# A change to a kernel

A Trainium2 kernel in raw Bass. Each change is traced through the code before it is run; then its result is given, and at the end why.

## The inputs

From the reference program:

~~~python
D_MODEL = 1024
BATCH = 1
SEQ = 1024
DEPTH = 1
CHUNK = 64
GDN_HEADS = 4
GDN_DK = 128
GDN_DV = 128
GDN_CONV = 4
SWA_Q_HEADS = 8
SWA_KV_HEADS = 2
SWA_HEAD_DIM = 64
WINDOW = 128
WIN_CHUNKS = WINDOW // CHUNK
D_MIX = GDN_HEADS * GDN_DV + SWA_Q_HEADS * SWA_HEAD_DIM
GDN_QKV = 2 * GDN_HEADS * GDN_DK + GDN_HEADS * GDN_DV
GDN_Z = GDN_HEADS * GDN_DV
SWA_Q = SWA_Q_HEADS * SWA_HEAD_DIM
SWA_KV = SWA_KV_HEADS * SWA_HEAD_DIM
D_PROJ = GDN_QKV + GDN_Z + 2 * GDN_HEADS + SWA_Q + 2 * SWA_KV
N_GROUPS = 4
EXPERTS_PER_GROUP = 4
N_EXPERTS = N_GROUPS * EXPERTS_PER_GROUP
TOP_K = 2
D_EXPERT = 256
EPS = 1e-6
kernel_name = "hybrid_gdn_swa_sink_hier_moe"
_drawn_inputs = setup_inputs
def setup_inputs(seed: int = 0) -> dict:
    key = jax.random.key(seed)
    ks = jax.random.split(key, 20)
    f32 = jnp.float32
    nrm = lambda k, shape, s: jax.random.normal(k, shape, f32) * s
    dt = jnp.exp(jax.random.uniform(ks[4], (DEPTH, GDN_HEADS), f32, np.log(1e-3), np.log(1e-1)))
    return {
        "x": jax.random.normal(ks[0], (BATCH, SEQ, D_MODEL), f32),
        "attn_norm_g": 1.0 + nrm(ks[1], (DEPTH, D_MODEL), 0.02),
        "w_in": nrm(ks[2], (DEPTH, D_MODEL, D_PROJ), D_MODEL ** -0.5),
        "conv_w": nrm(ks[3], (DEPTH, GDN_CONV, GDN_QKV), GDN_CONV ** -0.5),
        "gdn_a_log": jnp.log(jax.random.uniform(ks[5], (DEPTH, GDN_HEADS), f32, 1.0, 16.0)),
        "gdn_dt_bias": dt + jnp.log(-jnp.expm1(-dt)),
        "gdn_out_norm_g": 1.0 + nrm(ks[6], (DEPTH, GDN_DV), 0.02),
        "swa_q_norm_g": 1.0 + nrm(ks[7], (DEPTH, SWA_HEAD_DIM), 0.02),
        "swa_k_norm_g": 1.0 + nrm(ks[8], (DEPTH, SWA_HEAD_DIM), 0.02),
        "swa_sinks": nrm(ks[9], (DEPTH, SWA_Q_HEADS), 0.5),
        "w_out": nrm(ks[10], (DEPTH, D_MIX, D_MODEL), D_MIX ** -0.5),
        "ffn_norm_g": 1.0 + nrm(ks[11], (DEPTH, D_MODEL), 0.02),
        "w_group": nrm(ks[12], (DEPTH, D_MODEL, N_GROUPS), D_MODEL ** -0.5),
        "b_group": nrm(ks[13], (DEPTH, N_GROUPS), 0.01),
        "w_expert": nrm(ks[14], (DEPTH, D_MODEL, N_EXPERTS), D_MODEL ** -0.5),
        "b_expert": nrm(ks[15], (DEPTH, N_EXPERTS), 0.01),
        "w_gate_up": nrm(ks[16], (DEPTH, N_EXPERTS, D_MODEL, 2 * D_EXPERT), D_MODEL ** -0.5),
        "w_down": nrm(ks[17], (DEPTH, N_EXPERTS, D_EXPERT, D_MODEL), D_EXPERT ** -0.5),
    }
def setup_inputs(seed=0):
    import zlib
    import numpy as np
    out = dict(_drawn_inputs(seed))
    spreads = {}
    factors = {'attn_norm_g': 2.721,
     'gdn_out_norm_g': 13.13,
     'swa_q_norm_g': 8.0,
     'swa_k_norm_g': 8.0,
     'swa_sinks': 8.0,
     'b_group': 64.0,
     'b_expert': 64.0,
     'ffn_norm_g': 8.0}
    for name, (base, spread) in spreads.items():
        noise = np.random.default_rng([zlib.crc32(name.encode()), seed]).standard_normal(out[name].shape)
        drawn = base * np.exp(spread * noise) if base else spread * noise
        out[name] = __import__('jax').numpy.asarray(drawn.astype(out[name].dtype))
    for name, factor in factors.items():
        out[name] = (out[name] * factor).astype(out[name].dtype)
    return out
~~~

## The kernel

This version passes the check below. Parts that the changes do not touch are left out, as marked.

~~~python
from collections import namedtuple
from contextlib import ExitStack
import numpy as np
import concourse.bass as bass
from concourse import mybir
F32 = mybir.dt.float32
I32 = mybir.dt.int32
ALU = mybir.AluOpType
ACT = mybir.ActivationFunctionType
AX_X = mybir.AxisListType.X
P = 128
EPS = 1e-6
D = 1024
T = 1024
NT = T // P
KD = D // P
# ... lines 17 to 21 left out
CH = 64
# ... lines 23 to 32 left out
GROUPS, EPG, NE, DE = 4, 4, 16, 256
NL = GROUPS + NE
TOPK = 2
RANKS = T // P
SPILL = 12
RING = 4
AHEAD = NT - 2
IN, OUT = 3, 3
HIN, HOUT = 4, 4
ORDER = [EPG * (i % GROUPS) + i // GROUPS for i in range(NE)]
LEVELS = [2, 4, 8, 16, 32, 64]
LO, HI = HALVES = slice(0, CH), slice(CH, 2 * CH)
# ... lines 45 to 48 left out
def build(nc, x, attn_norm_g, w_in, conv_w, a_log, dt_bias, out_norm_g, q_norm_g, k_norm_g, sinks,
          w_out, ffn_norm_g, b_group, b_expert, w_router, w_gate_up, w_down, out, dbg=None):
    with ExitStack() as ctx:
# ... lines 52 to 59 left out
        eye = sb("eye", [CH])
        ones = sb("ones", [P])
# ... lines 62 to 65 left out
        gain2 = sb("gain2", [KD])
# ... lines 67 to 96 left out
        X = sb("X", [H, P])
        Y = sb("Y", [H, P])
        Xd, Yd, a10T = X[:, :, 0:CH], Y[:, :, 0:CH], Y[0:CH, :, CH:P]
        V_S = sb("V_S", [2 * H, P])
        V, S = V_S[:, 0:H, :], V_S[:, H:2 * H, :]
# ... lines 102 to 107 left out
        free = w_sb[:, :, :].rearrange("p k n -> p (k n)")
# ... lines 109 to 119 left out
        ring = [(part(KD, 2 * DE), part(DE // P, D)) for _ in range(RING - 1)]
# ... lines 121 to 125 left out
        cum = part(NT, NE)
        rank = part(AHEAD, NE)
        rank_of, expert_of, mod_of, comb_of, gate_of = [part(TOPK, NT) for _ in range(5)]
        past_ranks = part(TOPK, NT, RANKS)
        prefer, iota_e, steps_f = part(GROUPS), part(NE), part(RANKS)
        iota_i = part(P).bitcast(I32)
        iota_f, row_f = part(P), part(TOPK, NT)
        over = part(NE, RANKS - 2)
# ... lines 134 to 137 left out
        full_f, powers, half_f = part(NE + 1), part(NE + 1), part(NE)
        full, third = part(1).bitcast(I32), part(1).bitcast(I32)
        gate_h, in_row, same = part(2 * NE), part(1), part(2, P)
        table = part(2, P)
# ... lines 142 to 157 left out
        hgT = flat(ctmp)[:, 0:D].rearrange("p (k n) -> p k n", n=P)
# ... lines 159 to 163 left out
        gluT = [Y[:, 2 * b:2 * b + 2, :] for b in range(2)]
        gluT_half = [flat(ctmp)[:, D + c * P:D + c * P + P].rearrange("p (k n) -> p k n", n=CH) for c in range(2)]
        sums = [flat(gsz), qkn[:, 0:8, :].rearrange("p h n -> p (h n)")]
        sel_eq, sel_in = [flat(t)[:, 0:4 * P].rearrange("p (j n) -> p j n", j=4) for t in (V, S)]
        hot_mod = [flat(ci)[:, u * P:(u + 1) * P] for u in range(12)] + [left[:, u * P:(u + 1) * P] for u in range(4)]
        hot_row = [pqkv[:, u * P:(u + 1) * P] for u in range(12)] + [left[:, u * P:(u + 1) * P] for u in range(4, 8)]
        hot_gate = ([xt[:, u * P:(u + 1) * P] for u in range(8)] + [flat(hT)[:, u * P:(u + 1) * P] for u in range(8)])
        n_gu = KD * 2 * DE
        ring.append((flat(wo_sb)[:, 0:n_gu].rearrange("p (k n) -> p k n", k=KD),
                     flat(wo_sb)[:, n_gu:n_gu + 2 * D].rearrange("p (k n) -> p k n", k=2)))
        yT, hT2, r, o, o2 = pT, pT, vt, X, Y
        pm = [ctx.enter_context(nc.psum_tensor(f"pm{i}", [P, 512], F32)) for i in range(8)]
        def heads(bank, n=P):
            return bank[:, 0:4 * n].rearrange("p (h n) -> p h n", h=4)
        def wide(ap4, n=P):
            return ap4.unsqueeze(2).broadcast_to([P, ap4.shape[1], n])
# ... lines 180 to 182 left out
        F = sems("ssx_ready h_scaled h_turned hT_ready chunk_done chunk_copied halo_ready conv_step"
# ... lines 184 to 191 left out
        R = sems("iotas route_step exp_in exp_out picks counts hots gate_hots rows_summed gates_summed rows_ready halves_ready"
                 " table_ready ready texp_ready spill_ready", "route_")
        A = sems("exp_in exp_out picks ranked rank_ready hots", "ahead_")
        M = sems("turned hT_ready gu_done summed combined tanh_ready glu_step gluT_ready down_done y_ready", "slots_")
# ... lines 196 to 203 left out
        def nth(i, c=0):
            return 3 * i + c + 1 if i < NE else 2 * NE + i + 1
        def rows_copied(i, c=0):
            return 4 * i + c + 2 if i < NE else 2 * NE + 2 * i + 2
        def product(i, part):
            return 4 * i + (2, 3, 4, 1)[part] if i < NE else 2 * NE + 2 * i + part + 1
# ... lines 210 to 215 stand in the diff
        def run_tiles(start, front, body, late, eng):
            start(0)
            front(0)
            body(0, 1, None, 2)
# ... lines 220 to 225 left out
        def _(sp):
            sp.dma_start(xt[:, :], x[0, 0:P, :]).then_inc(L.x_loaded, 16)
            def load_w(c):
                c0, n = CHUNKS[c]
                sp.dma_start(w_sb[:, :, c0:c0 + n],
                             w_in[0, :, c0:c0 + n].rearrange("(k p) n -> p k n", p=P)).then_inc(w_loaded[c], 16)
            load_w(0)
            def load_rest(t):
# ... lines 234 to 238 left out
                sp.dma_start(wo_sb[:, :, :], w_out[0].rearrange("(k p) n -> p k n", p=P)).then_inc(wo_loaded, 16)
            def load_x(t):
                if later(t):
                    sp.wait_ge(F.h_turned, t)
                    sp.dma_start(xt[:, :], x[0, bass.ts(t, P), :]).then_inc(L.x_loaded, 16)
            def load_gate_up(i):
                if i >= RING:
                    sp.wait_ge(M.gu_done, nth(i - RING, 2))
                sp.dma_start(ring[i % RING][0],
                             w_gate_up[0, ORDER[i]].rearrange("(k p) n -> p k n", p=P)).then_inc(w1_loaded[i % RING], 16)
            def load_down(i):
                if i >= RING:
                    sp.wait_ge(M.down_done, product(i - RING, FIRST))
                sp.dma_start(ring[i % RING][1],
                             w_down[0, ORDER[i]].rearrange("(k p) n -> p k n", p=P)).then_inc(w2_loaded[i % RING], 16)
            def store(t):
                sp.wait_ge(B.xm_ready, 2 * t + 2)
                sp.dma_start(out[0, bass.ts(t, P), :], xr).then_inc(L.mid_stored, 16)
                sp.wait_ge(B.hm_ready, t + 1)
                sp.dma_start(h_mid[bass.ts(t, P), :], y_mix[:, :]).then_inc(L.mid_stored, 16)
            def body(t, nx, pv, nn):
                if nn is not None:
                    load_x(nn)
                if nx is None:
                    sp.wait_ge(F.chunk_done, 6 * NT)
# ... lines 264 to 268 left out
                sp.wait_ge(B.p_turned, t + 1)
                if nx is None:
                    sp.wait_ge(L.mid_stored, 32 * t)
                    sp.wait_ge(B.hm_turned, 2 * t)
                sp.dma_start(xr, x[0, bass.ts(t, P), :]).then_inc(L.xr_loaded, 16)
            run_tiles(lambda t: None, load_rest, body, store, sp)
            sp.wait_ge(B.out_done, 2 * NT)
            load_gate_up(RING - 1)
            load_down(RING - 1)
# ... lines 278 to 290 stand in the diff
                    e = sp.value_load(texp[0:1, j:j + 1], min_val=0, max_val=NE - 1)
                    sp.wait_ge(M.gu_done, nth(NE + j) - 1)
                    sp.dma_start(ring[0][0], w_gate_up[0, bass.ds(e, 1)].rearrange("o (k p) n -> p (o k) n", p=P)
                                 ).then_inc(w1_loaded[0], 16)
                    sp.wait_ge(M.down_done, product(NE + j, LEFT) - 1)
                    sp.dma_start(ring[0][1], w_down[0, bass.ds(e, 1)].rearrange("o (k p) n -> p (o k) n", p=P)
                                 ).then_inc(w2_loaded[0], 16)
                for i in range(NE + SPILL - OUT, NE + SPILL):
                    sp.wait_ge(y_moved[i % OUT], 32 * uses(i, OUT))
        @block.tensor
        def _(pe):
            def mm(o_, l_, r_, start=True, stop=True):
                return pe.matmul(o_, lhsT=l_, rhs=r_, start=start, stop=stop, skip_group_check=True)
            def turn(o_, in_):
                return pe.transpose(o_, in_, ident[:, :])
            picks = both_picks.rearrange("p t g e -> p (t g e)")
            cums = cum.rearrange("p t e -> p (t e)")
# ... lines 308 to 314 left out
            def project(t, c, ks=range(KD)):
                c0, n = CHUNKS[c]
                if ks[0] == 0:
                    if c < 2:
                        pe.wait_ge(F.hT_ready, 2 * t + 2)
# ... lines 320 to 363 left out
            def rank_ahead():
                n = AHEAD * NE
                pe.wait_ge(F.chunk_copied, 6 * NT)
                pe.wait_ge(A.picks, 1)
                mm(pm[1][:, 0:n], upper_strict[:, :], picks[:, 0:n], True, False)
                mm(pm[1][:, 0:n], ones[:, :], cums[:, 0:n], False, True).then_inc(A.ranked, 1)
            def rows_ahead():
                for c in range(TOPK):
                    for t in range(AHEAD):
                        u = c * NT + t
                        pe.wait_ge(A.hots, c * AHEAD + t + 1)
# ... lines 375 to 393 left out
            def body(t, nx, pv, nn):
# ... lines 395 to 453 left out
                for l in range(n):
# ... lines 455 to 496 left out
                    elif l == 3:
                        ahead(3, range(4, KD))
                        ahead(4, range(0, 2))
                    elif l == 4:
                        ahead(4, range(2, KD))
                    elif l == 5:
# ... lines 503 to 510 left out
                    if l < n - 1:
                        for h in range(H):
                            for c in HALVES:
                                if l < n - 2 or c == LO:
                                    ins = mm(pm[2][c, h * CH:(h + 1) * CH], XTd[c, h, :], Yd[c, h, :])
# ... lines 516 to 521 left out
                    for h in range(H):
                        if l < n - 1:
                            for c in HALVES:
                                ins = mm(pm[5][c, h * CH:(h + 1) * CH], Yd[c, h, :], XTd[c, h, :])
                        else:
                            ins = mm(pm[5][LO, h * CH:(h + 1) * CH], Yd[HI, h, :], XT[HI, h, CH:P])
                    ins.then_inc(B.zt_done, 1)
                    if l == 2:
# ... lines 530 to 532 left out
                        for g in range(GRP):
                            for kv, half in ((0, 0), (1, 1), (0, 1), (1, 0)):
# ... lines 535 to 537 left out
                                ins = mm(pm[6 + kv][half * CH:(half + 1) * CH, g * P:(g + 1) * P],
                                         qT[kv * DH:(kv + 1) * DH, g, half * CH:(half + 1) * CH], keys)
# ... lines 540 to 542 left out
                for h in range(QH):
                    kv, g = h // GRP, h % GRP
                    for half in range(2):
                        ins = mm(pm[6 + kv][half * CH:(half + 1) * CH, g * (DH + 1):(g + 1) * (DH + 1)],
                                 pT[:, h, half * CH:(half + 1) * CH], vWin[:, half, kv, :])
# ... lines 548 to 569 left out
            n = (NT - AHEAD) * NE
            before = cum[:, AHEAD:AHEAD + 1, :].broadcast_to([P, NT - AHEAD, NE])
            pe.wait_ge(R.picks, 1)
            pe.wait_ge(A.rank_ready, 1)
            mm(pm[1][:, 0:n], upper_strict[:, :], picks[:, AHEAD * NE:], True, False)
            for t in range(AHEAD, NT - 1):
                mm(pm[1][:, (t + 1 - AHEAD) * NE:n], ones[:, :], both_picks[:, t:t + 1].rearrange("p t g e -> p t (g e)")
                   .broadcast_to([P, NT - 1 - t, NE]), False, False)
            mm(pm[1][:, 0:n], ones[:, :], before, False, True).then_inc(R.counts, 1)
            for t in range(AHEAD, NT):
                mm(pm[2][:, 0:NE], ones[:, :], picks[:, t * NE:(t + 1) * NE], t == AHEAD, False)
            mm(pm[2][:, 0:NE], ones[:, :], cum[:, AHEAD, :], False, True).then_inc(R.counts, 1)
            late_hots = [c * NT + t for c in range(TOPK) for t in range(AHEAD, NT)]
            pe.wait_ge(R.hots, 1)
            for u in late_hots:
                ins = mm(pm[0][:, 0:P], hot_mod[u], hot_row[u], False, u == late_hots[-1])
            ins.then_inc(R.rows_summed, 1)
            pe.wait_ge(R.rows_ready, 1)
            for c in range(2):
                ins = mm(pm[4][:, c * NE:(c + 1) * NE], same[:, c, :], table[:, 0, NE:2 * NE])
            ins.then_inc(R.rows_summed, 1)
# ... lines 591 to 625 stand in the diff
                pe.wait_ge(w1_loaded[w], 16 * n + 16)
                pe.wait_ge(M.hT_ready, rows_copied(i))
                if i > 1:
                    pe.wait_ge(M.gluT_ready, nth(i - 2))
                    pe.wait_ge(M.y_ready, added(min(i, NE + 1) - 2, SECOND))
                for c in range(2 * DE // P):
                    for k in range(KD):
# ... lines 633 to 656 stand in the diff
                    pe.wait_ge(w2_loaded[w], 16 * m + 16)
# ... lines 658 to 667 stand in the diff
                bank = (pm[5], pm[2 + i % 2])[c]
                pe.wait_ge(w2_loaded[w], 16 * m + 16)
                pe.wait_ge(M.gluT_ready, nth(i, c + 1))
                if i and c == 0:
                    pe.wait_ge(M.y_ready, added(i - 1, FIRST))
                if i == 0 and c == 0:
                    pe.wait_ge(R.table_ready, 1)
                def products():
                    for k in range(DE // P):
                        for n, half in enumerate(HALVES):
                            ins = mm(bank[half, :], gluT_half[c][:, k, :], ring[w][1][:, k, n * 512:(n + 1) * 512], k == 0, k == 1)
                    return ins
                if_filled(i, c, bank, products, M.down_done)
            turn_rows(0)
            for i in range(NE + 1):
# ... lines 683 to 709 stand in the diff
                    gate_up(i)
                    down(i, 0)
                    down(i, 1)
        @block.scalar
        def _(act):
# ... lines 715 to 718 left out
            def copy_chunk(t, c):
                c0, n = CHUNKS[c]
                act.wait_ge(F.chunk_done, 6 * t + c + 1)
                if c < 3:
                    if c == 0:
                        act.wait_ge(F.halo_ready, t + 1)
                    act.activation(ci[:, H * c:H * c + H, HALO:HALO + P], heads(pm[BANK[c]]),
# ... lines 726 to 775 left out
            def copy_yT(t):
                act.wait_ge(B.y_turned, t + 1)
                act.activation(yT[:, 0:4, :], heads(pm[6]), ACT.Copy)
                act.activation(yT[:, 4:8, :], heads(pm[7]), ACT.Copy).then_inc(B.yT_ready, 1)
# ... lines 780 to 782 left out
            def late(t):
                act.wait_ge(B.y_turned, t + 1)
                act.activation(yT[:, 4:8, :], heads(pm[7]), ACT.Copy).then_inc(B.yT_ready, 1)
                act.wait_ge(B.y_turned, t + 2)
                act.activation(yT[:, 0:4, :], heads(pm[2]), ACT.Copy).then_inc(B.yT_ready, 1)
# ... lines 788 to 790 left out
            def body(t, nx, pv, nn):
# ... lines 792 to 799 left out
                act.activation(vt[:, :, :], heads(pm[3]), ACT.Copy).then_inc(B.vt_ready, 1)
# ... lines 801 to 811 left out
                act.activation(Xd, heads(pm[2], CH), ACT.Copy).then_inc(B.x0_copied, 1)
                for l in range(len(LEVELS)):
                    act.wait_ge(B.y_done, 6 * t + l + 1)
                    rows_ = HI if l == len(LEVELS) - 1 else slice(0, P)
                    act.activation(Yd[rows_], heads(pm[3], CH)[rows_], ACT.Copy).then_inc(B.y_copied, 1)
# ... lines 817 to 819 left out
                    if l == 2:
                        act.wait_ge(B.swa_turned, t + 1)
                        act.activation(qT[:, :, :], heads(pm[6]), ACT.Copy).then_inc(B.qT_ready, 1)
# ... lines 823 to 840 left out
                act.activation(pT[:, 4:8, :], heads(pm[7]), ACT.Copy).then_inc(B.pT_ready, 1)
                ahead(5)
                if nx is None:
                    act.wait_ge(A.exp_in, 1)
                    act.activation(ex[:, 0:AHEAD, :], ex[:, 0:AHEAD, :], ACT.Exp).then_inc(A.exp_out, 1)
# ... lines 846 to 873 left out
            act.activation(ex[:, AHEAD:NT, :], ex[:, AHEAD:NT, :], ACT.Exp).then_inc(R.exp_out, 1)
            def gate_tanh(i):
                act.wait_ge(M.gu_done, nth(i))
                if i:
                    act.wait_ge(M.gluT_ready, nth(i - 1))
                act.activation(tnh, pm[2 + i % 2][:, 0:DE], ACT.Tanh, scale=0.5).then_inc(M.tanh_ready, 1)
            def copy_sums(i, c):
                act.wait_ge(M.gu_done, nth(i, c + 1))
                if i:
                    act.wait_ge(M.combined, 2 * i + c - 1)
                act.activation(sums[c], pm[6 + c][:, :], ACT.Copy).then_inc(M.summed, 1)
            def half_tanh(i, c):
                act.wait_ge(M.combined, 2 * i + c + 1)
                if i:
                    act.wait_ge(M.gluT_ready, nth(i - 1, c + 1))
                act.activation(tnh_half[c], pm[6 + c][:, 0:P], ACT.Tanh, scale=0.5).then_inc(M.tanh_ready, 1)
            act.wait_ge(R.ready, 1)
            spilled = act.value_load(full[0:1, 0:1], min_val=0, max_val=2 ** (NE + 1) - 1)
# ... lines 892 to 901 left out
        def _(v):
            def stepper(sem, t, per):
                count = [0]
                def step(ins):
                    count[0] += 1
                    ins.then_inc(sem, 1)
                    v.wait_ge(sem, per * t + count[0])
# ... lines 909 to 918 left out
            def over_last(ap2, n):
                return ap2.unsqueeze(len(ap2.shape)).broadcast_to(list(ap2.shape) + [n])
            def tt(dst, a, b, op):
                route_step(v.tensor_tensor(dst, a, b, op))
# ... lines 923 to 980 left out
            def gate_hot(c, t):
                return v.tensor_scalar(hot_gate[c * NT + t], iota_f, comb_of[:, c, t:t + 1], gate_of[:, c, t:t + 1],
                                       ALU.is_equal, ALU.mult)
            def picks_ahead():
# ... lines 985 to 990 left out
                ins.then_inc(A.picks, 1)
# ... lines 992 to 1004 left out
            class Front:
# ... lines 1006 to 1014 left out
                def copy_hT(self):
# ... lines 1016 to 1018 left out
                    for b in range(2):
                        v.tensor_tensor(hT[:, 4 * b:4 * b + 4, :], heads(pm[b]), wide(gain1[:, 4 * b:4 * b + 4]),
                                        ALU.mult).then_inc(F.hT_ready, 1)
# ... lines 1022 to 1038 left out
                def attention_norm(self):
# ... lines 1040 to 1047 left out
                    v.tensor_tensor(qkn[:, QH:, :], tail[:, SK0:SV0].rearrange("p (h n) -> p h n", n=DH),
                                    wide(fs[:, 42 + QH:52], DH), ALU.mult).then_inc(F.qkn_ready, 1)
# ... lines 1050 to 1085 left out
            class Late:
# ... lines 1087 to 1101 left out
                def copy_hT2(self):
                    for b in range(2):
                        v.wait_ge(B.hm_turned, 2 * self.t + b + 1)
                        v.tensor_tensor(hT2[:, 4 * b:4 * b + 4, :], heads(late_banks(self.t)[b]),
                                        wide(gain2[:, 4 * b:4 * b + 4]), ALU.mult).then_inc(B.hT2_ready, 1)
# ... lines 1107 to 1118 left out
            def body(t, nx_, pv_, nn_):
# ... lines 1120 to 1125 left out
                def mask_a(l):
                    if l > 1:
                        v.wait_ge(B.y_done, 6 * t + l - 1)
                    v.tensor_tensor(aTm[:, l % 2, :, 0:CH], aTd,
                                    level_mask[:, l + 1:l + 2, :].broadcast_to([P, H, CH]), ALU.mult).then_inc(B.aTm_ready, 1)
# ... lines 1131 to 1146 left out
                v.tensor_tensor(kd[:, :, :], heads(pm[2]), wide(ekl), ALU.mult).then_inc(B.kd_ready, 1)
# ... lines 1148 to 1156 left out
                v.tensor_tensor(aTd[HI], heads(pm[3])[HI, :, CH:P], aT[HI, :, CH:P], ALU.mult).then_inc(B.aT_ready, 1)
                v.wait_ge(B.aT_ready, t + 1)
                step(v.tensor_tensor(XTd, aTd, level_mask[:, 0:1, :].broadcast_to([P, H, CH]), ALU.mult))
                v.tensor_tensor(XTd, eye[:, None, :].broadcast_to([P, H, CH]), XTd, ALU.subtract).then_inc(B.xT0_ready, 1)
# ... lines 1161 to 1163 left out
                v.tensor_tensor(qkT[:, :, :], heads(pm[5]), dT[:, :, :], ALU.mult).then_inc(B.qkT_ready, 1)
# ... lines 1165 to 1168 left out
                for l in range(len(LEVELS)):
# ... lines 1170 to 1174 left out
                    if l < len(LEVELS) - 1:
                        rows_ = LO if l == len(LEVELS) - 2 else slice(0, P)
                        v.tensor_tensor(Xd[rows_], Xd[rows_], heads(pm[2], CH)[rows_], ALU.subtract).then_inc(B.x_updated, 1)
# ... lines 1178 to 1182 left out
                    if l < len(LEVELS) - 2:
                        v.tensor_tensor(XTd, XTd, heads(pm[5], CH), ALU.subtract).then_inc(B.xT_updated, 1)
                    elif l == len(LEVELS) - 2:
                        v.tensor_tensor(XT[LO, :, 0:CH], XTd[LO], heads(pm[5], CH)[LO], ALU.subtract)
                        v.tensor_tensor(XT[HI, :, CH:P], XTd[HI], heads(pm[5], CH)[HI], ALU.subtract).then_inc(B.xT_updated, 1)
                    else:
                        v.tensor_scalar(XT[LO, :, CH:P], heads(pm[5], CH)[LO], -1.0, None, ALU.mult).then_inc(B.xT_updated, 1)
# ... lines 1190 to 1206 left out
                    if l == 0:
# ... lines 1208 to 1212 left out
                        step(v.tensor_tensor(V[:, :, :], heads(pm[4]), wide(eg), ALU.mult))
# ... lines 1214 to 1217 left out
                    if l == 2:
# ... lines 1219 to 1223 left out
                        for kv in range(KVH):
                            src = heads(pm[6 + kv])
# ... lines 1226 to 1231 left out
                            ins = v.tensor_reduce(top[:, 4 * kv:4 * kv + 4], src, AX_X, ALU.max)
# ... lines 1233 to 1235 left out
                        for kv in range(KVH):
                            src = sc_[:, 4 * kv:4 * kv + 4, :] if not later(t) else heads(pm[6 + kv])
                            v.tensor_tensor(sc_[:, 4 * kv:4 * kv + 4, :], src, wide(top[:, 4 * kv:4 * kv + 4]),
# ... lines 1239 to 1241 left out
                v.tensor_tensor(V[:, :, :], heads(pm[3]), wide(beta), ALU.mult).then_inc(B.v_ready, 1)
                if nn:
                    nn.copy_hT()
                if nx:
                    step(v.tensor_tensor(S[:, :, :], S[:, :, :], wide(cd), ALU.mult))
# ... lines 1247 to 1256 left out
                for kv in range(KVH):
                    ins = v.tensor_tensor(
                        y_mix[:, HP + 256 * kv:HP + 256 * kv + 256].rearrange("p (g n) -> p g n", n=DH),
                        pv_out[kv][:, :, 0:DH], wide(bs[:, 104 + 4 * kv:108 + 4 * kv], DH), ALU.mult)
                ins.then_inc(B.yb_ready, 1)
                if nx:
                    v.wait_ge(B.s_done, t + 1)
                    v.tensor_tensor(S[:, :, :], S[:, :, :], heads(pm[5]), ALU.add).then_inc(B.s_updated, 1)
                v.wait_ge(B.o2_done, t + 1)
                step(v.tensor_tensor(o[:, :, :], o[:, :, :], heads(pm[4]), ALU.add))
                v.scalar_tensor_tensor(o[:, :, :], o[:, :, :], float(P) ** -0.5, wide(bs[:, 28:32]), ALU.mult,
# ... lines 1268 to 1270 left out
                step(v.tensor_reduce(bs[:, 72:76], o2[:, :, :], AX_X, ALU.add))
                rsqrt(step, bs[:, 76:80], bs[:, 80:84], bs[:, 84:88], bs[:, 72:76], 1.0 / P)
                step(v.tensor_tensor(o[:, :, :], o[:, :, :], wide(bs[:, 76:80]), ALU.mult))
# ... lines 1274 to 1288 left out
                step(v.scalar_tensor_tensor(to_f[:, 0:n], row, -1.0, none[:, 0:n], ALU.add, ALU.add))
                return v.tensor_copy(to[:, 0:n], to_f[:, 0:n])
            def half_rows_of(row, n, to):
                step(v.tensor_scalar(none[:, 0:n], row, 0.0, 8192.0, ALU.is_equal, ALU.mult))
# ... lines 1293 to 1298 stand in the diff
            route_picks(AHEAD, NT - AHEAD).then_inc(R.picks, 1)
            v.wait_ge(R.picks, 1)
            route_experts(AHEAD, NT - AHEAD)
            v.wait_ge(R.counts, 1)
            route_rows(AHEAD, NT - AHEAD, pm[1][:, 0:(NT - AHEAD) * NE].rearrange("p (t e) -> p t e", e=NE))
            for c in range(TOPK):
                for t in range(AHEAD, NT):
                    ins = row_hots(c, t)
            ins.then_inc(R.hots, 1)
            v.wait_ge(R.rows_summed, 1)
            step(v.tensor_copy(table[:, 0, :], pm[0][:, 0:P]))
            rows_of(table[:, 0, 0:NE], NE, slot_rows).then_inc(R.rows_ready, 1)
            v.wait_ge(R.counts, 2)
            v.tensor_scalar(full_f[:, 0:NE], pm[2][:, 0:NE], P + 0.5, None, ALU.is_gt)
            step(v.tensor_reduce(full_f[:, NE:NE + 1], pm[2][:, 0:NE], AX_X, ALU.max))
            step(v.tensor_scalar(full_f[:, NE:NE + 1], full_f[:, NE:NE + 1], 2 * P + 0.5, None, ALU.is_gt))
            tt(full_f, full_f, powers, ALU.mult)
            step(v.tensor_reduce(gmax[:, 0:1], full_f, AX_X, ALU.add))
            v.tensor_scalar(half_f, pm[2][:, 0:NE], P + CH + 0.5, None, ALU.is_gt)
            step(v.tensor_copy(full, gmax[:, 0:1]))
            tt(half_f, half_f, powers[:, 0:NE], ALU.mult)
            step(v.tensor_reduce(gmax[:, 1:2], half_f, AX_X, ALU.add))
            v.tensor_copy(third, gmax[:, 1:2]).then_inc(R.ready, 1)
            v.wait_ge(R.rows_summed, 2)
            half_rows_of(pm[4][:, 0:2 * NE], 2 * NE, half_slots).then_inc(R.halves_ready, 1)
            v.wait_ge(R.ready, 1)
# ... lines 1325 to 1333 stand in the diff
                step(v.tensor_reduce(spill_of, over, AX_X, ALU.add))
                step(v.tensor_tensor_scan(spill_to, ones[:, 0:NE], spill_of, 0.0, ALU.mult, ALU.add))
                tt(past, spill_to.unsqueeze(1).broadcast_to([P, SPILL, NE]), over_last(iota_f[:, 0:SPILL], NE), ALU.is_le)
                step(v.tensor_reduce(texp_f, past, AX_X, ALU.add))
                step(v.tensor_scalar(base_f, texp_f, float(NE - 1), None, ALU.min))
                v.tensor_copy(texp, base_f).then_inc(R.texp_ready, 1)
                v.wait_ge(R.texp_ready, 1)
                tt(past, past, spill_to.unsqueeze(1).broadcast_to([P, SPILL, NE]), ALU.mult)
                step(v.tensor_reduce(base_f, past, AX_X, ALU.max))
                tt(comb_f, iota_f[:, 2:SPILL + 2], base_f, ALU.subtract)
                step(v.scalar_tensor_tensor(comb_f, comb_f, float(NE), texp_f, ALU.mult, ALU.add))
                step(v.tensor_scalar(texp_f, texp_f, NE - 0.5, 1000.0, ALU.is_gt, ALU.mult))
                tt(comb_f, comb_f, texp_f, ALU.add)
                for j in range(0, SPILL, 4):
                    n = min(4, SPILL - j)
                    tt(sel_eq[:, 0:n, :], iota_f.unsqueeze(1).broadcast_to([P, n, P]), over_last(comb_f[:, j:j + n], P),
                       ALU.is_equal)
                    for src, dst in ((0, row_d), (1, gate_d)):
# ... lines 1352 to 1364 stand in the diff
                if i:
                    v.wait_ge(M.gu_done, nth(i - 1, c + 1))
                v.tensor_tensor(hgT_half[c].rearrange("p k (d n) -> p k d n", d=2),
                                heads(pm[c]).rearrange("p k (d n) -> p k d n", d=2), by_half,
                                ALU.mult).then_inc(M.hT_ready, 1)
            def swiglu(i):
                bank = pm[2 + i % 2]
                v.wait_ge(M.tanh_ready, nth(i))
                if i > 1:
                    v.wait_ge(M.down_done, product(i - 2, RIGHT))
                v.scalar_tensor_tensor(tnh, tnh, 1.0, bank[:, 0:DE], ALU.add, ALU.mult).then_inc(M.glu_step, 1)
                v.wait_ge(M.glu_step, nth(i))
                v.scalar_tensor_tensor(gluT[i % 2].rearrange("p k n -> p (k n)"), tnh, 0.5, bank[:, DE:2 * DE], ALU.mult,
                                       ALU.mult).then_inc(M.gluT_ready, 1)
            def half_swiglu(i, c):
                v.wait_ge(M.tanh_ready, nth(i, c + 1))
# ... lines 1381 to 1384 left out
                v.wait_ge(M.glu_step, nth(i, c + 1))
                v.scalar_tensor_tensor(gluT_half[c].rearrange("p k n -> p (k n)"), t, 0.5, pm[6 + c][:, P:2 * P], ALU.mult,
                                       ALU.mult).then_inc(M.gluT_ready, 1)
            def add_out(i, n):
                y = yo[i % OUT][:, n * 512:n * 512 + 512]
# ... lines 1390 to 1396 stand in the diff
                v.wait_ge(M.down_done, product(i, FIRST + c))
                bank = (pm[5], pm[2 + i % 2])[c]
# ... lines 1399 to 1405 stand in the diff
            for i in range(NE + 1):
                if i < NE:
                    copy_half(i, 0)
                    copy_half(i, 1)
# ... lines 1410 to 1415 stand in the diff
                if i + 1 < NE:
                    copy_rows(i + 1)
                if i:
# ... lines 1419 to 1425 stand in the diff
                spill_rows()
                for i in range(NE, NE + SPILL):
                    copy_rows(i)
                    swiglu(i)
# ... lines 1430 to 1432 left out
        def _(g):
            made = ctx.enter_context(nc.semaphore("pool_made"))
            count = [0]
            def step(ins):
                count[0] += 1
                ins.then_inc(made, 1)
                g.wait_ge(made, count[0])
# ... lines 1440 to 1442 left out
            step(g.memset(ones[:, :], 1.0))
# ... lines 1444 to 1461 left out
            for c in HALVES:
                step(g.tensor_copy(eye[c, :], ident[c, c]))
            step(g.memset(key_mask[:, :], 0.0))
            step(g.memset(key_mask[0:CH, CH:P], -BIG))
# ... lines 1466 to 1472 left out
            def copy(dst, src):
                p, n = src.start_partition(), src.shape
                one = ones[p:p + n[0], 0:1] if len(n) == 2 else ones[p:p + n[0], 0:1].unsqueeze(2)
# ... lines 1476 to 1493 left out
            def body(t, nx, pv, nn):
# ... lines 1495 to 1502 left out
                copy(vWin[CH:P, 0, :, 0:DH], vWin[CH:P, 1, :, 0:DH]).then_inc(B.vOld_ready, 1)
# ... lines 1504 to 1506 left out
                copy(vWin[0:CH, 0, :, 0:DH], vin[0:CH]).then_inc(B.vWin_ready, 1)
# ... lines 1508 to 1514 left out
            step(g.iota(iota_i[:, 0:TOPK * NT], [[0, TOPK], [P, NT]], base=1, channel_multiplier=1))
            step(g.tensor_copy(row_f, iota_i[:, 0:TOPK * NT].rearrange("p (c t) -> p c t", c=TOPK)))
            step(g.iota(iota_i[:, 0:RANKS], [[P, RANKS]], base=P, channel_multiplier=0))
            step(g.tensor_copy(steps_f, iota_i[:, 0:RANKS]))
# ... lines 1519 to 1522 left out
            for c, half in enumerate(HALVES):
                step(g.memset(in_row[half, :], float(c - 2)))
                for n in range(2):
                    step(g.tensor_copy(same[:, n, half], ident[:, n * CH:(n + 1) * CH]))
            g.memset(cum[:, 0, :], 0.0).then_inc(R.iotas, 1)
            rows_of_h = h_mid.rearrange("t (d n) -> (t d) n", d=2)
            rows_of_out = out[0].rearrange("t (d n) -> (t d) n", d=2)
            def slots(i):
                if i >= NE:
                    return bass.IndirectOffsetOnAxis(spill_slots[:, i - NE:i - NE + 1], 0)
                return bass.IndirectOffsetOnAxis(slot_rows[:, ORDER[i]:ORDER[i] + 1], 0)
            def slots_half(i, c):
                e = NE * c + ORDER[i]
                return bass.IndirectOffsetOnAxis(half_slots[:, e:e + 1], 0)
            def gather(i):
                if i >= IN:
                    g.wait_ge(gathered[i % IN], 16 * uses(i - IN, IN))
                    g.wait_ge(M.turned, nth(i - IN))
                g.indirect_dma_start(hg[i % IN], None, h_mid, slots(i),
                                     bounds_check=T - 1, oob_is_err=False).then_inc(gathered[i % IN], 16)
            def gather_half(i, c):
                u = 2 * i + c
                if u >= HIN:
                    g.wait_ge(half_gathered[u % HIN], 16 * uses(u - HIN, HIN))
                    g.wait_ge(M.turned, nth(i - HIN // 2, c + 1))
# ... lines 1548 to 1566 left out
            def scatter(i):
                g.wait_ge(M.y_ready, added(i, RIGHT))
                g.indirect_dma_start(out[0], slots(i), yo[i % OUT], None,
                                     bounds_check=T - 1, oob_is_err=False).then_inc(y_moved[i % OUT], 16)
            def scatter_half(i, c):
                u = 2 * i + c
                g.wait_ge(M.y_ready, added(i, FIRST + c))
                g.indirect_dma_start(rows_of_out, slots_half(i, c), yo_half[u % HOUT], None,
                                     bounds_check=2 * T - 1, oob_is_err=False).then_inc(half_moved[u % HOUT], 16)
            g.wait_ge(L.mid_stored, 32 * NT)
            g.wait_ge(R.rows_ready, 1)
            for i in range(IN):
                gather(i)
            g.wait_ge(R.halves_ready, 1)
# ... lines 1581 to 1586 stand in the diff
                    gather_base(i)
                    for c in range(2):
                        gather_base_half(i, c)
                if i + IN < NE:
                    gather(i + IN)
                if i + HIN // 2 < NE:
                    for c in range(2):
                        gather_half(i + HIN // 2, c)
                if i:
# ... lines 1596 to 1603 stand in the diff
                    g.wait_ge(half_moved[u % HOUT], 32 * uses(u, HOUT))
                for i in range(NE - OUT, NE):
                    g.wait_ge(y_moved[i % OUT], 32 * uses(i, OUT))
                for i in range(NE, NE + SPILL):
                    gather(i)
# ... lines 1609 to 1634 left out
~~~

## The check

Each version is built for the chip and then run in the instruction-level simulator with its race detector on. The run must end, and the outputs must be finite and agree with the reference within bounds. A version can fail by a data race, a semaphore race, a deadlock, NaN or inf, wrong values, a read of memory that it has not written, or a refusal by the build. The simulator fills memory that was never written with NaN and refuses most reads of bytes that still belong to an earlier tile.

## Change 1, to the kernel above

~~~diff
--- before.py
+++ after.py
@@ -210,6 +210,8 @@
         def added(i, part):
             return 4 * i + (1, 3, 4, 2)[part] if i < NE else 2 * NE + 2 * i + part + 1
         LEFT, RIGHT, FIRST, SECOND = range(4)
+        def down_bank(i, n):
+            return pm[0] if i == NE - 1 and n else pm[4]
         block = ctx.enter_context(nc.Block())
         def later(t):
             return not isinstance(t, int) or t > 0
@@ -278,13 +280,13 @@
             for i in range(RING, NE):
                 load_gate_up(i)
                 load_down(i)
+            sp.wait_ge(R.ready, 1)
+            spilled = sp.value_load(full[0:1, 0:1], min_val=0, max_val=2 ** (NE + 1) - 1)
             sp.wait_ge(L.mid_stored, 32 * NT)
             for i in range(NE - OUT, NE):
                 sp.wait_ge(y_moved[i % OUT], 32 * uses(i, OUT))
             for u in range(2 * NE - HOUT, 2 * NE):
                 sp.wait_ge(half_moved[u % HOUT], 32 * uses(u, HOUT))
-            sp.wait_ge(R.ready, 1)
-            spilled = sp.value_load(full[0:1, 0:1], min_val=0, max_val=2 ** (NE + 1) - 1)
             with sp.If(spilled > 2 ** NE - 1):
                 sp.wait_ge(R.texp_ready, 1)
                 for j in range(SPILL):
@@ -591,35 +593,54 @@
             pe.wait_ge(R.ready, 1)
             spilled = pe.value_load(full[0:1, 0:1], min_val=0, max_val=2 ** (NE + 1) - 1)
             thirds = pe.value_load(third[0:1, 0:1], min_val=0, max_val=2 ** NE - 1)
-            for u in range(TOPK * NT):
-                pe.wait_ge(R.gate_hots, u + 1)
-                ins = mm(pm[5][:, 0:P], hot_mod[u], hot_gate[u], u == 0, u == TOPK * NT - 1)
-            ins.then_inc(R.gates_summed, 1)
+            def sum_gates():
+                for u in range(TOPK * NT):
+                    pe.wait_ge(R.gate_hots, u + 1)
+                    ins = mm(pm[5][:, 0:P], hot_mod[u], hot_gate[u], u == 0, u == TOPK * NT - 1)
+                ins.then_inc(R.gates_summed, 1)
+                pe.wait_ge(R.table_ready, 1)
+                for c in range(2):
+                    ins = mm(pm[5][:, P + c * NE:P + (c + 1) * NE], same[:, c, :], table[:, 1, NE:2 * NE])
+                ins.then_inc(R.gates_summed, 1)
             def nothing(bank):
-                return mm(bank[LO, 0:CH], eye[LO, :], eye[LO, :])
+                return mm(bank[LO, 0:4], eye[LO, :], eye[LO, 0:4])
             def if_filled(i, c, bank, products, signal):
                 e = ORDER[i]
                 with pe.If((spilled, thirds)[c] % 2 ** (e + 1) > 2 ** e - 1):
                     products().then_inc(signal, 1)
                 with pe.Else():
                     nothing(bank).then_inc(signal, 1)
+            def if_filled_both(i, banks, free, products, signal):
+                e = ORDER[i]
+                free(0)
+                with pe.If(spilled % 2 ** (e + 1) > 2 ** e - 1):
+                    products(0).then_inc(signal, 1)
+                    free(1)
+                    with pe.If(thirds % 2 ** (e + 1) > 2 ** e - 1):
+                        products(1).then_inc(signal, 1)
+                    with pe.Else():
+                        nothing(banks[1]).then_inc(signal, 1)
+                with pe.Else():
+                    nothing(banks[0]).then_inc(signal, 2)
             def weights(i):
                 return (0, NE // RING + i - NE) if i >= NE else (i % RING, i // RING)
             def turn_rows(i):
                 pe.wait_ge(gathered[i % IN], 16 * uses(i, IN))
+                if i == NE:
+                    pe.wait_ge(M.y_ready, added(i - 1, RIGHT))
                 if i:
                     pe.wait_ge(M.hT_ready, rows_copied(i, 0) - 2)
                 for k in range(KD):
                     ins = turn(pm[k // 4][:, (k % 4) * P:(k % 4 + 1) * P], hg[i % IN][:, k * P:(k + 1) * P])
                 ins.then_inc(M.turned, 1)
-            def turn_half(i, c):
-                u = 2 * i + c
-                def products():
+            def turn_halves(i):
+                def products(c):
+                    u = 2 * i + c
                     pe.wait_ge(half_gathered[u % HIN], 16 * uses(u, HIN))
                     for k in range(4):
                         ins = turn(pm[c][:, k * P:(k + 1) * P], hg_half[u % HIN][:, k * P:(k + 1) * P])
                     return ins
-                if_filled(i, c, pm[c], products, M.turned)
+                if_filled_both(i, pm[0:2], lambda c: None, products, M.turned)
             def gate_up(i):
                 w, n = weights(i)
                 bank = pm[2 + i % 2]
@@ -633,24 +654,26 @@
                         ins = mm(bank[:, c * P:(c + 1) * P], ring[w][0][:, k, c * P:(c + 1) * P], hgT[:, k, :],
                                  k == 0, k == KD - 1)
                 ins.then_inc(M.gu_done, 1)
-            def gate_up_half(i, c):
+            def gate_up_halves(i):
                 w, n = weights(i)
-                pe.wait_ge(M.hT_ready, rows_copied(i, c + 1))
-                if i:
-                    pe.wait_ge(M.gluT_ready, nth(i - 1, c + 1))
-                def products():
+                def free(c):
+                    pe.wait_ge(M.hT_ready, rows_copied(i, c + 1))
+                    if i:
+                        pe.wait_ge(M.gluT_ready, nth(i - 1, c + 1))
+                def products(c):
                     for k in range(4):
                         for d, half in enumerate(HALVES):
                             ins = mm(pm[6 + c][half, :], hgT_half[c][:, k, half], ring[w][0][:, 4 * d + k, :], k == 0, k == 3)
                     return ins
-                if_filled(i, c, pm[6 + c], products, M.gu_done)
-            def combine(i, c):
-                pe.wait_ge(M.summed, 2 * i + c + 1)
-                def products():
+                if_filled_both(i, pm[6:8], free, products, M.gu_done)
+            def combine(i):
+                def free(c):
+                    pe.wait_ge(M.summed, 2 * i + c + 1)
+                def products(c):
                     for k in range(4):
                         ins = mm(pm[6 + c][:, k * CH:(k + 1) * CH], sums[c][:, k * P:(k + 1) * P], eye[:, :])
                     return ins
-                if_filled(i, c, pm[6 + c], products, M.combined)
+                if_filled_both(i, pm[6:8], free, products, M.combined)
             def down(i, n):
                 w, m = weights(i)
                 if n == 0:
@@ -658,10 +681,10 @@
                     pe.wait_ge(M.gluT_ready, nth(i))
                     if i:
                         pe.wait_ge(M.y_ready, added(i - 1, RIGHT))
-                else:
+                elif i != NE - 1:
                     pe.wait_ge(M.y_ready, added(i, LEFT))
                 for k in range(DE // P):
-                    ins = mm(pm[4][:, :], gluT[i % 2][:, k, :], ring[w][1][:, k, n * 512:(n + 1) * 512], k == 0, k == 1)
+                    ins = mm(down_bank(i, n)[:, :], gluT[i % 2][:, k, :], ring[w][1][:, k, n * 512:(n + 1) * 512], k == 0, k == 1)
                 ins.then_inc(M.down_done, 1)
             def down_half(i, c):
                 w, m = weights(i)
@@ -683,27 +706,21 @@
                 if i < NE:
                     gate_up(i)
                 if i == 0:
-                    pe.wait_ge(R.table_ready, 1)
-                    for c in range(2):
-                        ins = mm(pm[5][:, P + c * NE:P + (c + 1) * NE], same[:, c, :], table[:, 1, NE:2 * NE])
-                    ins.then_inc(R.gates_summed, 1)
+                    sum_gates()
                 if i < NE:
-                    turn_half(i, 0)
-                    turn_half(i, 1)
+                    turn_halves(i)
                 if i:
                     down_half(i - 1, 1)
                     down(i - 1, 0)
                 if i < NE:
-                    gate_up_half(i, 0)
-                    gate_up_half(i, 1)
+                    gate_up_halves(i)
                 if i + 1 < NE:
                     turn_rows(i + 1)
                 if i:
                     down(i - 1, 1)
                     down_half(i - 1, 0)
                 if i < NE:
-                    combine(i, 0)
-                    combine(i, 1)
+                    combine(i)
             with pe.If(spilled > 2 ** NE - 1):
                 for i in range(NE, NE + SPILL):
                     turn_rows(i)
@@ -1293,6 +1310,13 @@
                 step(v.scalar_tensor_tensor(to_f[:, 0:n], row, 2.0, none[:, 0:n], ALU.mult, ALU.add))
                 step(v.tensor_scalar(to_f[:, 0:n], to_f[:, 0:n], in_row, None, ALU.add))
                 return v.tensor_copy(to[:, 0:n], to_f[:, 0:n])
+            def copy_rows(i):
+                v.wait_ge(M.turned, nth(i))
+                if i:
+                    v.wait_ge(M.gu_done, nth(i - 1))
+                for n in range(2):
+                    v.tensor_tensor(hgT[:, 4 * n:4 * n + 4, :], heads(pm[n]), wide(gain2[:, 4 * n:4 * n + 4]),
+                                    ALU.mult).then_inc(M.hT_ready, 1)
             route_groups(AHEAD, NT - AHEAD)
             route_first(AHEAD, NT - AHEAD)
             route_second(AHEAD, NT - AHEAD, R.exp_in)
@@ -1325,9 +1349,11 @@
             v.wait_ge(A.exp_out, 1)
             v.wait_ge(R.exp_out, 1)
             step(gates(0, NT))
-            for c in range(TOPK):
-                for t in range(NT):
-                    gate_hot(c, t).then_inc(R.gate_hots, 1)
+            for t in range(NT):
+                gate_hot(0, t).then_inc(R.gate_hots, 1)
+            copy_rows(0)
+            for t in range(NT):
+                gate_hot(1, t).then_inc(R.gate_hots, 1)
             tt(over, over_last(pm[2][:, 0:NE], RANKS - 2), steps_f[:, 1:RANKS - 1].unsqueeze(1)
                .broadcast_to([P, NE, RANKS - 2]), ALU.is_gt)
             def spill_rows():
@@ -1352,13 +1378,6 @@
                         tt(sel_in[:, 0:n, :], sel_eq[:, 0:n, :], table[:, src:src + 1, :].broadcast_to([P, n, P]), ALU.mult)
                         step(v.tensor_reduce(dst[:, j:j + n], sel_in[:, 0:n, :], AX_X, ALU.add))
                 rows_of(row_d, SPILL, spill_slots).then_inc(R.spill_ready, 1)
-            def copy_rows(i):
-                v.wait_ge(M.turned, nth(i))
-                if i:
-                    v.wait_ge(M.gu_done, nth(i - 1))
-                for n in range(2):
-                    v.tensor_tensor(hgT[:, 4 * n:4 * n + 4, :], heads(pm[n]), wide(gain2[:, 4 * n:4 * n + 4]),
-                                    ALU.mult).then_inc(M.hT_ready, 1)
             by_half = gain2.rearrange("p (d k) -> p k d", d=2).unsqueeze(3).broadcast_to([P, 4, 2, CH])
             def copy_half(i, c):
                 v.wait_ge(M.turned, nth(i, c + 1))
@@ -1390,7 +1409,7 @@
                 gate = table[:, 1, ORDER[i]:ORDER[i] + 1] if i < NE else gate_d[:, i - NE:i - NE + 1]
                 v.wait_ge(y_moved[i % OUT], 32 * uses(i, OUT) - 16)
                 v.wait_ge(M.down_done, product(i, n))
-                v.scalar_tensor_tensor(y, pm[4][:, :], gate, y, ALU.mult, ALU.add).then_inc(M.y_ready, 1)
+                v.scalar_tensor_tensor(y, down_bank(i, n)[:, :], gate, y, ALU.mult, ALU.add).then_inc(M.y_ready, 1)
             def add_half(i, c):
                 u, e = 2 * i + c, NE * c + ORDER[i]
                 v.wait_ge(half_moved[u % HOUT], 32 * uses(u, HOUT) - 16)
@@ -1399,7 +1418,6 @@
                 v.scalar_tensor_tensor(yo_half[u % HOUT], bank[:, :], gate_h[:, e:e + 1], yo_half[u % HOUT], ALU.mult,
                                        ALU.add).then_inc(M.y_ready, 1)
             spilled = v.value_load(full[0:1, 0:1], min_val=0, max_val=2 ** (NE + 1) - 1)
-            copy_rows(0)
             v.wait_ge(R.gates_summed, 1)
             v.tensor_copy(table[:, 1, :], pm[5][:, 0:P]).then_inc(R.table_ready, 1)
             v.wait_ge(R.table_ready, 1)
@@ -1410,6 +1428,8 @@
                 if i == 0:
                     v.wait_ge(R.gates_summed, 2)
                     v.tensor_copy(gate_h, pm[5][:, P:P + 2 * NE]).then_inc(R.table_ready, 1)
+                if i == NE - 1:
+                    swiglu(i)
                 if i:
                     add_out(i - 1, 0)
                     add_half(i - 1, 1)
@@ -1419,7 +1439,8 @@
                     add_out(i - 1, 1)
                     add_half(i - 1, 0)
                 if i < NE:
-                    swiglu(i)
+                    if i < NE - 1:
+                        swiglu(i)
                     half_swiglu(i, 0)
                     half_swiglu(i, 1)
             with v.If(spilled > 2 ** NE - 1):
@@ -1581,6 +1602,7 @@
             for i in range(HIN // 2):
                 gather_half(i, 0)
                 gather_half(i, 1)
+            spilled = g.value_load(full[0:1, 0:1], min_val=0, max_val=2 ** (NE + 1) - 1)
             g.wait_ge(R.gates_summed, 1)
             for i in range(NE + 1):
                 if i < NE:
@@ -1596,8 +1618,6 @@
                     scatter(i - 1)
                     scatter_half(i - 1, 1)
                     scatter_half(i - 1, 0)
-            g.wait_ge(R.ready, 1)
-            spilled = g.value_load(full[0:1, 0:1], min_val=0, max_val=2 ** (NE + 1) - 1)
             with g.If(spilled > 2 ** NE - 1):
                 g.wait_ge(R.spill_ready, 1)
                 for u in range(2 * NE - HOUT, 2 * NE):
~~~

### Trace

Step 1. The hunks in order.
- `down_bank`: sends the product of expert 15, n=1 to pm[0] instead of pm[4].
- SP: the `R.ready` wait and `value_load` move earlier.
- PE: the gate sum becomes `sum_gates()`, called at i == 0 after `gate_up(0)`. `nothing` shrinks to 4 columns. `if_filled_both` nests the two half tests and can increment by 2. `turn_rows(16)` gains a `y_ready` wait. `turn_halves`, `gate_up_halves` and `combine` use the nesting (pm[0:2], pm[6:8]). `down(15,1)` drops its `y_ready` wait.
- Vector: `copy_rows` is defined earlier, and `copy_rows(0)` moves between the two sets of `gate_hot`, ahead of the `over` computation. `add_out` uses `down_bank`. `swiglu(15)` moves ahead of `add_out(14,·)`.
- Pool: `value_load(full)` moves up and its `R.ready` wait is removed.

Step 2. SP: `R.ready` is still waited on before `full` is loaded. SP then waits on stores and moves, and `R.ready` depends on nothing that SP issues after its wait for it, so there is no cycle.

Step 3. Pool: does the early load of `full` have an ordering? The removed wait was `g.wait_ge(R.ready, 1)`. Pool has already passed `g.wait_ge(R.halves_ready, 1)`. On Vector, `step(v.tensor_copy(full, gmax[:, 0:1]))` waits for its own completion, and `half_rows_of(...).then_inc(R.halves_ready, 1)` is issued later. So halves_ready = 1 implies that `full` is written. Closed by that `step`.

Step 4. Can the new order of gate sums deadlock? PE after `R.ready` runs `turn_rows(0)`, which needs only gathered[0]; Pool issues `gather(0)` after `R.rows_ready`, ahead of its `R.gates_summed` wait. PE increments M.turned to 1 = nth(0). Vector does eight `gate_hot(0, t)`, then `copy_rows(0)` passes on M.turned 1 and raises M.hT_ready to 2. PE's `gate_up(0)` waits `rows_copied(0)` = 2. Then `sum_gates` counts R.gate_hots to 16, which Vector reaches without further waits on PE. Vector waits R.gates_summed 1, copies the table, raises table_ready to 1, and PE makes gates_summed 2. No cycle stands here.

Step 5. Which banks does `gate_up(0)` touch, now that it precedes the gate sum? `bank = pm[2 + i % 2]` gives pm[2] for i = 0, and the loop writes `bank[:, c * P:(c + 1) * P]` for c = 0..3, all 512 columns, beginning with columns 0..127. Its waits are `w1_loaded[w]` (16·0+16) and `M.hT_ready` 2; those on `M.gluT_ready` and `M.y_ready` hold only for i > 1.

Step 6. Who still reads pm[2]? The expert counts sit in `pm[2][:, 0:NE]`. The reads for `full_f` and `half_f` come before `R.ready`, which PE waits for. One read remains: `tt(over, over_last(pm[2][:, 0:NE], RANKS - 2), ...)`, and it is unconditional. In the new order Vector runs: hots of c=0, `copy_rows(0)`, hots of c=1, then `tt(over, ...)`. The hT_ready increments are therefore issued before the `over` read.

Step 7. Does any other line hold `gate_up(0)` until `over` is done? In the earlier order `copy_rows(0)` came after `over`, a `route_step` operation that completes first, so hT_ready 2 stood for the read. Also PE had to collect 16 gate hots before `turn_rows(0)`. Now PE needs only hT_ready 2, and its first wait on R.gate_hots comes in `sum_gates`, after `gate_up(0)`. w1_loaded[0] is a weight load, which says nothing about Vector. In the other direction, Vector waits for no gu_done before `over`. So a TensorE write to pm[2] columns 0..15 and a Vector read of the same columns have no order in either direction.

Step 8. Is the overlap real in time? After hT_ready 2, PE begins 32 matmuls into pm[2], while Vector has eight small `gate_hot` operations before `over`. The Trainium skill's PSUM page says that TensorE writing and VectorE reading one bank and quadrant at once is a collision error that the hardware does not arbitrate. Besides the conflict, `over` may see gate-up products instead of counts; it feeds only `spill_rows`, so the values matter only with a spill. The race does not depend on that branch.

Step 9. Nested halves: `thirds` bits are set for counts above 192.5, `spilled` bits above 128.5, so a set third implies a set spill bit. With no spill, `then_inc(signal, 2)` matches the two increments of the other paths. Skipping `free(1)` skips a write of pm[7] as well, and `turn_rows(i+1)` waits hT_ready 4(i+1)+2−2 = 4i+4, which covers both `copy_half` reads of pm[0] and pm[1]. `nothing` has K=64, M=64, N=4, a legal matmul.

Step 10. Tail: `down(15,1)` writes pm[0] at i = 16. Its last reader, `copy_half(15,0)`, is covered by `free(0)` in `gate_up_halves(15)`, hT_ready `rows_copied(15,1)`. No `turn_rows(16)` runs until the spill branch, where it waits `added(15, RIGHT)`. `swiglu(15)` still follows `half_swiglu(14,·)`, so gluT_ready 46 keeps its place; it waits only for `down_done` of expert 13. These close.

Step 11. Weighing: the bank order for the tail, the counts of the nested branches and the early load on Pool all close. The moved `copy_rows(0)` releases `gate_up(0)` into pm[2] ahead of the still pending `over` read, and no printed wait orders the two. This is unconditional code met at the first expert, and the race detector is expected to report it. The forecast is a data race on pm[2].

Verdict before the run: it fails with a data race (chance of passing: 4 in 100).

### Result

The version failed with a data race.

~~~text
PsumBankConflict: PSUM bank conflict (core 0): PE WRITE(pm2) and the earlier DVE READ(pm2) both use PSUM bank 2, partitions 0-31, and nothing orders them: the earlier instruction is DVE instruction #1588 and engine PE is only synchronized with DVE instructions through #1579.
Prior Instruction I-11115 : DVE TensorTensor out=[dt.float32@w_sb_set+20924:[[22592, 128], [1, 96]]] in=[dt.float32@pm2_set:[[512, 128], [1, 16], [0, 6]], dt.float32@w_sb_set+20645:[[22592, 128], [0, 16], [1, 6]]] op=AluOpType.is_gt  update:S[route_route_step]++1
Current Instruction I-4160 :  PE Matmult wait:S[slots_hT_ready]>=2 out=[dt.float32@pm2_set:[[512, 128], [1, 128]]] in=[dt.float32@ctmp_set:[[1536, 128], [1, 128]], dt.float32@w_sb_set:[[22592, 128], [1, 128]]] start_tensor_calc=True stop_tensor_calc=False tile_size=(128, 128) tile_position=(0, 0) 
~~~

## Trying a fix

Step 7 found this: the prior DVE instruction #1588 is the `over` read of `pm[2]`, nine instructions past #1579, the last that `slots_hT_ready` >= 2 covers. The repair tried here completes that read before `copy_rows(0)` signals.

~~~diff
--- before.py
+++ after.py
@@ -1352,9 +1352,9 @@
             for t in range(NT):
                 gate_hot(0, t).then_inc(R.gate_hots, 1)
+            tt(over, over_last(pm[2][:, 0:NE], RANKS - 2), steps_f[:, 1:RANKS - 1].unsqueeze(1)
+               .broadcast_to([P, NE, RANKS - 2]), ALU.is_gt)
             copy_rows(0)
             for t in range(NT):
                 gate_hot(1, t).then_inc(R.gate_hots, 1)
-            tt(over, over_last(pm[2][:, 0:NE], RANKS - 2), steps_f[:, 1:RANKS - 1].unsqueeze(1)
-               .broadcast_to([P, NE, RANKS - 2]), ALU.is_gt)
             def spill_rows():
                 step(v.tensor_reduce(spill_of, over, AX_X, ALU.add))
~~~

The `tt` read now finishes through `route_step` before either increment of `copy_rows(0)`, so `M.hT_ready` at 2 covers it. Its inputs are ready after `R.counts` 2, and no semaphore total changes. `copy_rows(0)` still precedes the second gate hots. The remaining risk is a race that this one hid: the left-out placement of `tnh`, now written by ScalarE possibly during the gate sum, or the nested branches. These look likely sound. Chance of passing: 85 in 100.

The patched version passed the check.

The instruction numbers in the note above the patch come from the message; step 7 found only that no wait orders the two accesses. The patch puts the read before the release of `gate_up(0)`, and in the simulator the conflict is gone; the patched version was not run on a chip. It cures the fault and gives up little: one more Vector operation precedes `copy_rows(0)`, while the change's order is kept. The remark on the placement of `tnh` was a guess at left-out lines. A PE wait ahead of `gate_up(0)` for a later `over` would also serve, but would hold it behind the second gate hots.

## Why change 1 failed

The rule comes from the Trainium skill's PSUM page: TensorE writing and VectorE reading one bank and quadrant at once raises `PSUM_COLLISION`, without arbitration. A semaphore value orders only what its increments follow. Before the change, `copy_rows(0)` came after `over`, and `tt` waited for completion. A chip is exposed if the two meet in time, and even without a collision a late read takes products for counts.

The trace in hindsight. The forecast was right. Steps 5 to 7 decided it, and they hold.

In step 10, "gluT_ready 46 keeps its place" holds: `swiglu(15)` raises it to nth(15) = 3·15 + 1 = 46. The 32 matmuls of step 8 (4 times 8) also stand. Step 10 is false in one detail: `swiglu(15)` does not wait only for `down_done` of expert 13, since it first waits for `M.tanh_ready` 46, which follows `gate_up(15)`, and then for its own `M.glu_step` 46. The patched version has the same order and passed, so the conclusion stands.

The result settles the doubt about a hidden order in the left-out lines: the checker found none. Steps 9 and 10, on the nested branches and pm[0] at the tail, are supported by the patched version in the simulator only.

To carry over. When a block that releases another engine is moved earlier, list the accesses that it used to follow and now precedes. Check for each that some other wait orders it against whatever the released engine reads or writes in the same PSUM bank and quadrant, and against any conflicting access to the same bytes of SBUF.
